# A change to a kernel

A Trainium2 kernel in raw Bass. Each change is traced through the code before it is run; then its result is given, and at the end why.

## The inputs

From the reference program:

~~~python
D_MODEL = 1024
BATCH = 1
SEQ = 256
DEPTH = 2
CHUNK = 64
N_MIXERS = 2
N_CONV_LAYERS = (DEPTH + 1) // 2
N_MLA_LAYERS = DEPTH // 2
CONV_WIDTH = 31
MLA_HEADS = 8
MLA_NOPE = 128
MLA_ROPE = 64
MLA_V = 128
MLA_Q_RANK = 384
MLA_KV_RANK = 256
ROPE_THETA = 10000.0
Q_BLOCK = 128
PEER_HEADS = 8
PEER_N_KEYS = 128
PEER_N_EXPERTS = PEER_N_KEYS * PEER_N_KEYS
PEER_D_QUERY = 256
PEER_TOPK = 16
PEER_TOKEN_BLOCK = 128
LN_EPS = 1e-5
RMS_EPS = 1e-6
DEEPNORM_ALPHA = (2 * DEPTH) ** 0.25
DEEPNORM_BETA = (8 * DEPTH) ** -0.25
kernel_name = 'hybrid_conv_mla_peer_deepnorm'
_drawn_inputs = setup_inputs
def setup_inputs(seed: int = 0) -> dict:
    key = jax.random.key(seed)
    ks = jax.random.split(key, 32)
    f32 = jnp.float32
    D, L, Lc, Lm = D_MODEL, DEPTH, N_CONV_LAYERS, N_MLA_LAYERS
    nrm = lambda k, shape, s: jax.random.normal(k, shape, f32) * s
    gain = lambda k, shape: 1.0 + 0.02 * jax.random.normal(k, shape, f32)
    x = jax.random.normal(ks[0], (BATCH, SEQ, D), f32)
    offsets = jax.random.randint(ks[1], (BATCH, 1), 0, 4096, dtype=jnp.int32)
    positions = offsets + jnp.arange(SEQ, dtype=jnp.int32)[None, :]
    return {
        'x': x,
        'positions': positions,
        'conv_w_in': nrm(ks[2], (Lc, D, 2 * D), D ** -0.5),
        'conv_b_in': nrm(ks[3], (Lc, 2 * D), 0.02),
        'conv_w_dw': nrm(ks[4], (Lc, CONV_WIDTH, D), CONV_WIDTH ** -0.5),
        'conv_b_dw': nrm(ks[5], (Lc, D), 0.02),
        'conv_ln_g': gain(ks[6], (Lc, D)),
        'conv_ln_b': nrm(ks[7], (Lc, D), 0.02),
        'conv_w_out': nrm(ks[8], (Lc, D, D), D ** -0.5 * DEEPNORM_BETA),
        'conv_b_out': nrm(ks[9], (Lc, D), 0.02),
        'mla_w_in': nrm(ks[10], (Lm, D, MLA_Q_RANK + MLA_KV_RANK + MLA_ROPE), D ** -0.5),
        'mla_q_norm': gain(ks[11], (Lm, MLA_Q_RANK)),
        'mla_kv_norm': gain(ks[12], (Lm, MLA_KV_RANK)),
        'mla_w_uq': nrm(ks[13], (Lm, MLA_Q_RANK, MLA_HEADS * (MLA_NOPE + MLA_ROPE)), MLA_Q_RANK ** -0.5),
        'mla_w_uk': nrm(ks[14], (Lm, MLA_KV_RANK, MLA_HEADS * MLA_NOPE), MLA_KV_RANK ** -0.5),
        'mla_w_uv': nrm(ks[15], (Lm, MLA_KV_RANK, MLA_HEADS * MLA_V), MLA_KV_RANK ** -0.5 * DEEPNORM_BETA),
        'mla_w_out': nrm(ks[16], (Lm, MLA_HEADS * MLA_V, D), (MLA_HEADS * MLA_V) ** -0.5 * DEEPNORM_BETA),
        'peer_w_q': nrm(ks[17], (L, D, PEER_HEADS * PEER_D_QUERY), D ** -0.5),
        'peer_sub_keys': nrm(ks[18], (L, 2, PEER_N_KEYS, PEER_D_QUERY // 2), (PEER_D_QUERY // 2) ** -0.5),
        'peer_u': nrm(ks[19], (L, PEER_N_EXPERTS, D), D ** -0.5),
        'peer_v': nrm(ks[20], (L, PEER_N_EXPERTS, D), DEEPNORM_BETA),
        'ln1_g': gain(ks[21], (L, D)),
        'ln1_b': nrm(ks[22], (L, D), 0.02),
        'ln2_g': gain(ks[23], (L, D)),
        'ln2_b': nrm(ks[24], (L, D), 0.02),
    }
def setup_inputs(seed=0):
    import zlib
    import numpy as np
    out = dict(_drawn_inputs(seed))
    spreads = {}
    factors = {'mla_q_norm': 8.0, 'mla_kv_norm': 8.0}
    for name, (base, spread) in spreads.items():
        noise = np.random.default_rng([zlib.crc32(name.encode()), seed]).standard_normal(out[name].shape)
        drawn = base * np.exp(spread * noise) if base else spread * noise
        out[name] = __import__('jax').numpy.asarray(drawn.astype(out[name].dtype))
    for name, factor in factors.items():
        out[name] = (out[name] * factor).astype(out[name].dtype)
    return out
~~~

## The kernel

This version passes the check below. Parts that the changes do not touch are left out, as marked.

~~~python
from contextlib import ExitStack
import concourse.bass as bass
from concourse import mybir
F32 = mybir.dt.float32
F32R = mybir.dt.float32r
F16 = mybir.dt.float16
I32 = mybir.dt.int32
U32 = mybir.dt.uint32
ACT = mybir.ActivationFunctionType
ALU = mybir.AluOpType
AX = mybir.AxisListType
P = 128
D = 1024
T = 256
HALVES = T // P
KD = D // P
DEPTH = 2
ALPHA = float((2 * DEPTH) ** 0.25)
LN_EPS = 1e-5
RMS_EPS = 1e-6
TAPS = 31
PAD = TAPS - 1
ROW = PAD + T + 2
HEADS = 8
NOPE, ROPE = 128, 64
Q_RANK, KV_RANK = 384, 256
KQ, KKV = Q_RANK // P, KV_RANK // P
CHUNK = 64
SCALE = float((NOPE + ROPE) ** -0.5)
MASKED = -1e30
PH = 8
NKEYS = 128
TOPK = 16
HP = 2 * PH
LOWEST = -3.0e38
RING = 3
SPLIT = 80
BATCH = 8
BATCHES = T // BATCH
ROUNDS = BATCHES // 2
WIDTHS = [(0, SPLIT), (SPLIT, NKEYS)]
GATE_SCALE = 2.0 ** 15
assert RING * ROUNDS == NKEYS - SPLIT
STREAM = [("conv_in", 2 * KD), ("conv_out", KD), ("wq0", HP), ("u0", NKEYS), ("v0", NKEYS),
          ("mla_in", KQ + KKV + 2), ("mla_out", KD), ("wq1", HP), ("u1", NKEYS), ("v1", NKEYS)]
FIRST, BLOCKS = {}, {}
_g = 0
for _name, _n in STREAM:
    FIRST[_name], BLOCKS[_name] = _g, _n
    _g += _n
TOTAL = _g
LOW_BY = []
_cuts = [(0, "pool"), (FIRST["conv_out"] + RING, "vector")]
for _l in range(DEPTH):
    _cuts += [(FIRST[f"wq{_l}"], "pool"), (FIRST[f"wq{_l}"] + RING, "vector")]
    _cuts += [(FIRST[f"u{_l}"] + RING, "pool"), (FIRST[f"v{_l}"] + RING * (ROUNDS + 1), "vector")]
    if _l == 0:
        _cuts += [(FIRST["mla_in"], "pool")]
_made = {"pool": 0, "vector": 0}
for _i, (_a, _who) in enumerate(_cuts):
    _b = _cuts[_i + 1][0] if _i + 1 < len(_cuts) else TOTAL
    LOW_BY.append((_a, _b, _who, _made[_who]))
    _made[_who] += _b - _a
PROJECTED = {"conv_in": 0, "wq0": 2 * KD, "u0": 2 * KD + HP, "mla_in": 2 * KD + HP + NKEYS}
PROJECTED["wq1"] = PROJECTED["mla_in"] + BLOCKS["mla_in"]
PROJECTED["u1"] = PROJECTED["wq1"] + HP
PARTS = 2
PART = KD // PARTS
SPLITS_BEFORE = [PARTS + KD + HALVES * PARTS * _n for _n in range(2 * DEPTH - 1)]
C_BIN, C_BDW, C_LNG, C_LNB, C_TAPS = 0, 2 * KD, 3 * KD, 4 * KD, 5 * KD
CONV_COLS = 5 * KD + KD * TAPS
M_QN, M_KVN, M_FREQ = 0, KQ, KQ + KKV
MLA_COLS = KQ + KKV + 1
LN_ROWS = [3, 2, 2, 2]
def low_parts(a, b):
    for lo, hi, who, made in LOW_BY:
        if max(a, lo) < min(b, hi):
            yield max(a, lo), min(b, hi), who, made - lo
def in_threes(eng, a, b, body):
    rounds = (b - a) // RING
    if rounds >= 2:
        with eng.Fori(0, rounds) as i:
            for r in range(RING):
                body(i, a + r)
        a += RING * rounds
    for g in range(a, b):
        body(0, g)
def in_rounds(eng, a, rounds, body):
    for r in range(RING):
        body(0, 0, a + r, r)
    with eng.Fori(0, rounds - 2) as i:
        for r in range(RING):
            body(i, 1, a + RING + r, r)
    for r in range(RING):
        body(0, rounds - 1, a + RING * (rounds - 1) + r, r)
def program(nc, x_rows, x_cols, positions, conv_par, mla_par, ln_par, keys, w_uq, w_uk, w_uv,
            blocks, out):
    with ExitStack() as ctx:
        def sb(name, shape, dtype=F32):
            return ctx.enter_context(nc.sbuf_tensor(name, shape, dtype))
        def sem(name):
            return ctx.enter_context(nc.semaphore(name))
        big = sb("big", [P, NKEYS, T])
        raw = sb("raw", [P, RING, D])
        high = sb("high", [P, RING, D], F32R)
        low = sb("low", [P, RING, D], F32R)
        xT_high = sb("xT_high", [P, KD, T], F32R)
        xT_low = sb("xT_low", [P, KD, T], F32R)
        x = sb("x", [P, HALVES, D])
        aux = sb("aux", [P, 3 * D])
        iota = sb("iota", [P, P])
        ident = sb("ident", [P, P])
        ones = sb("ones", [P, P])
        chosenT = sb("chosenT", [P, 4, T], F16)
        iota_b = sb("iota_b", [P, P * BATCH], F16)
        onehot2 = sb("onehot2", [P, P * BATCH], F16)
        warm = sb("warm", [P, 1])
        stats = sb("stats", [P, 64])
        work = ctx.enter_context(nc.psum_tensor("work", [P, 4, 512], F32))
        y = ctx.enter_context(nc.psum_tensor("y", [P, 4, 512], F32))
        def room(slot, width, dtype=None):
            flat = big[:].rearrange("p b t -> p (b t)")[:, slot * T:slot * T + width]
            return flat if dtype is None else flat.bitcast(dtype)
        xT_in = room(0, KD * T).rearrange("p (k t) -> p k t", k=KD)
        conv_p = room(8, CONV_COLS)
        value = room(44, KD * T).rearrange("p (k t) -> p k t", k=KD)
        value_gate = room(52, KD * T).rearrange("p (k t) -> p k t", k=KD)
        padded = room(14, KD * ROW).rearrange("p (k t) -> p k t", k=KD)
        conv = room(24, KD * T).rearrange("p (k t) -> p k t", k=KD)
        squares = room(32, KD * T).rearrange("p (k t) -> p k t", k=KD)
        mean_c, var_c, std_c, rstd_c = (room(40 + n, T) for n in range(4))
        keysT = room(73, 2 * NKEYS).rearrange("p (s n) -> p s n", s=2)
        queryT = room(112, HP * T).rearrange("p (j t) -> p j t", j=HP)
        scores = room(96, HALVES * HP * NKEYS).rearrange("p (j n) -> p j n", n=NKEYS)
        top_v = room(80, HALVES * HP * TOPK)
        top_i = room(82, HALVES * HP * TOPK)
        cand_v = room(84, HALVES * PH * TOPK)
        cand_i = room(85, HALVES * PH * TOPK, U32)
        rank1_u, rank2_u = room(86, T, U32), room(87, T, U32)
        rank1, rank2 = room(88, T), room(89, T)
        sel_v = [room(90, TOPK), room(90, 2 * TOPK)[:, TOPK:]]
        sel_i = [room(91, TOPK, U32), room(91, 2 * TOPK, U32)[:, TOPK:]]
        row_a, row_b = [room(92, T), room(86, T)], [room(93, T), room(87, T)]
        gate_sum = room(94, HALVES * PH)
        gate_inv = room(95, HALVES * PH)
        match = room(96, PH * TOPK * TOPK)
        picked = room(104, PH * TOPK * TOPK)
        onehots = aux[:].bitcast(F16).rearrange("p (s q n) -> p s q n", s=2, q=3)
        chosen = aux[:, 16 * P:16 * P + 3 * T].rearrange("p (q t) -> p q t", q=3)
        latent = room(0, (KQ + KKV) * T).rearrange("p (k t) -> p k t", t=T)
        k_rot = room(5, 2 * T).rearrange("p (s t) -> p s t", s=2)
        lat_sq = room(7, (KQ + KKV) * T).rearrange("p (k t) -> p k t", t=T)
        pos_i = room(12, T, I32)
        angle, turns, turns_hi, turns_lo = (room(13 + n, T) for n in range(4))
        spare = room(17, T)
        cosT, sinT = room(18, T), room(19, T)
        rms = room(20, 2 * T).rearrange("p (s t) -> p s t", s=2)
        latent_n = room(22, (KQ + KKV) * T).rearrange("p (k t) -> p k t", t=T)
        k_turned = room(27, 2 * T).rearrange("p (s t) -> p s t", s=2)
        mla_p = room(29, MLA_COLS)
        mask = room(30, 3 * P)
        queries = room(32, 12 * T).rearrange("p (j t) -> p j t", t=T)
        q_turned = room(44, 4 * T).rearrange("p (j t) -> p j t", t=T)
        turn_tmp = room(48, 2 * T).rearrange("p (s t) -> p s t", s=2)
        keys_n = room(50, HEADS * T).rearrange("p (j t) -> p j t", t=T)
        values = room(58, HALVES * D).rearrange("p (h n) -> p h n", n=D)
        probs = room(66, 2 * 3 * P).rearrange("p (s n) -> p s n", s=2)
        probsT = room(69, 2 * 3 * P).rearrange("p (s n) -> p s n", s=2)
        att_st = room(72, 64)
        uq_w = room(74, 12 * KQ * P).rearrange("p (j k c) -> p j k c", k=KQ, c=P)
        uk_w = room(92, HEADS * KKV * P).rearrange("p (j k c) -> p j k c", k=KKV, c=P)
        uv_w = room(100, KKV * D).rearrange("p (k n) -> p k n", n=D)
        k_masked = room(108, 4 * 2 * T).rearrange("p (q s t) -> p q s t", q=4, s=2)
        landed = [sem(f"block_landed_{s}") for s in range(RING)]
        high_made = sem("high_made")
        low_made = {"pool": sem("low_made_by_pool"), "vector": sem("low_made_by_vector")}
        block_used = sem("block_used")
        emptied = sem("emptied")
        xT_in_ok = [sem(f"xT_input_in_{part}") for part in range(PARTS)]
        conv_par_in = sem("conv_parameters_in")
        keys_in = sem("keys_in")
        x_in = sem("x_in")
        ln_in = [sem(f"ln_rows_in_{n}") for n in range(2 * DEPTH)]
        mla_in = sem("mla_weights_in")
        consts = sem("constants_made")
        pool_fill = sem("pool_fill")
        a_high = sem("a_high_made")
        a_low = sem("a_low_made")
# ... lines 189 to 208 left out
        score_ok = sem("scores_copied")
        expo_in = sem("gates_centred")
        expo_ok = sem("gates_exponentiated")
        chosen_ok = sem("experts_chosen")
        chosen_mm = sem("chosen_transposed")
        chosenT_ok = sem("chosen_copied")
# ... lines 215 to 240 left out
        waits_taken = sem("waits_taken")
        def g_of(i, c):
            return i * RING + c
        def wait_apart(eng, semaphore, value):
            eng.wait_ge(semaphore, value)
            if not isinstance(value, int):
                eng.sem_inc(waits_taken, 1)
        def batches_before(layer, phase):
            return (2 * layer + phase) * BATCHES
        def token_parts(rows):
            return rows.rearrange("p (i t) -> p t i", t=BATCH)
        def spread_banks(phase, b):
            lo, hi = WIDTHS[phase]
            if phase == 0:
                bank = y[:, 2 * (b % 2):2 * (b % 2) + 2, 0:(hi - lo) * BATCH // 2]
            else:
                bank = work[:, b % 2:b % 2 + 1, 0:(hi - lo) * BATCH]
            return bank.rearrange("p u (t b) -> p u t b", b=hi - lo)
# ... lines 259 to 261 left out
        def _(sp):
            def load(name, i, c):
                slot = c % RING
                src = blocks[name[:-1] if name[-1] in "01" else name]
                at = i * RING + (c - FIRST[name])
                if name[-1] in "01":
                    src = src[int(name[-1])]
                sp.dma_start(raw[:, slot, :],
                             src[bass.ds(at, 1)].rearrange("o p c -> p (o c)")).then_inc(landed[slot], 16)
# ... lines 271 to 278 left out
            for name, _ in STREAM:
                a = max(FIRST[name], RING)
                for lo, hi, who, offset in low_parts(a - RING, end_of[name] - RING):
                    def one(i, c):
                        wait_apart(sp, high_made, g_of(i, c - RING + 1))
                        wait_apart(sp, low_made[who], g_of(i, c - RING + 1 + offset))
                        load(name, i, c)
                    in_threes(sp, lo + RING, hi + RING, one)
            for h in range(HALVES):
                sp.wait_ge(x_ready, 2 * (2 * DEPTH - 1) + h + 1)
                sp.dma_start(out[h], x[:, h, :]).then_inc(out_ok, 16)
            sp.wait_ge(out_ok, 16 * HALVES)
        def make_low(eng, ops, who, i, c):
            slot = c % RING
            eng.wait_ge(high_made, g_of(i, c + 1))
            ops.tensor_tensor(low[:, slot, :], raw[:, slot, :], high[:, slot, :].bitcast(F32),
                              ALU.subtract).then_inc(low_made[who], 1)
        @block.gpsimd
        def _(pool):
            def low_stage(a, b):
                in_threes(pool, a, b, lambda i, c: make_low(pool, nc.gpsimd, "pool", i, c))
            nc.gpsimd.iota(iota[:], [[1, P]], base=0, channel_multiplier=0,
                           allow_small_or_imprecise_dtypes=True).then_inc(consts, 1)
# ... lines 302 to 320 left out
        def _(pe):
            def wait_low(who, offset, i, c):
                pe.wait_ge(low_made[who], g_of(i, c + 1 + offset))
            def project_block(name, who, offset, i, c, splits=None):
                first = FIRST[name]
                wait_low(who, offset, i, c)
                if not (c < first + RING):
                    pe.wait_ge(emptied, g_of(i, c - RING + 1 - first + PROJECTED[name]))
                s = c % RING
                for k in range(KD):
# ... lines 331 to 333 left out
                    for n, (w, m) in enumerate(((high, xT_high), (high, xT_low), (low, xT_high))):
                        mm = nc.tensor.matmul(work[:, s, 0:T], w[:, s, cols], m[:, k, :],
                                              start=(k == 0 and n == 0),
                                              stop=(k == KD - 1 and n == 2))
                mm.then_inc(block_used, 1)
            def project(name, blocks=None, splits=None, skip=0):
                first = FIRST[name]
                for lo, hi, who, offset in low_parts(first + skip, first + (blocks or BLOCKS[name])):
                    def one(i, c):
                        project_block(name, who, offset, i, c)
                    head = min(hi, first + RING)
                    for g in range(lo, head):
                        project_block(name, who, offset, 0, g, splits if g == first else None)
                    in_threes(pe, max(lo, head), hi, one)
            def combine_block(a_slot, s, start, stop, halves=range(HALVES)):
                for h in halves:
                    rows = slice(h * P, (h + 1) * P)
                    for n, (a, v) in enumerate(((xT_high, high), (xT_high, low), (xT_low, high))):
                        for m in range(2):
                            mm = nc.tensor.matmul(y[:, 2 * h + m, :], a[:, a_slot, rows],
                                                  v[:, s, m * 512:(m + 1) * 512],
                                                  start=(start and n == 0), stop=(stop and n == 2))
                if HALVES - 1 in halves:
                    mm.then_inc(block_used, 1)
                return mm
            def combine_last(a_slots, g0):
                for h in range(HALVES):
                    for n in range(RING):
                        mm = combine_block(a_slots[n], (g0 + n) % RING, False, n == RING - 1, (h,))
                    if h == 0:
                        mm.then_inc(y_half, 1)
            def combine_all(name, wait_chunk):
                last = end_of[name] - RING
                for lo, hi, who, offset in low_parts(FIRST[name], end_of[name]):
                    for g in range(lo, hi):
                        wait_low(who, offset, 0, g)
                        t = g - FIRST[name]
                        wait_chunk(t)
                        if g < last:
                            combine_block(t, g % RING, t == 0, False)
                combine_last(range(KD - RING, KD), last)
            def column_sums(bank, col, src, chunks):
                for n, k in enumerate(chunks):
                    mm = nc.tensor.matmul(work[:, bank, col:col + T], ones[:], src[:, k, :],
                                          start=(n == 0), stop=(n == len(chunks) - 1))
                return mm
            def turn_x(n):
                for h in range(HALVES):
                    pe.wait_ge(x_ready, HALVES * n + h + 1)
                    for k in range(KD):
                        mm = nc.tensor.transpose(work[:, 2 * h + k // 4, (k % 4) * P:(k % 4 + 1) * P],
                                                 x[:, h, k * P:(k + 1) * P], ident[:])
                        if k % PART == PART - 1:
                            mm.then_inc(x_turned, 1)
            def wait_xT(n):
                pe.wait_ge(xT_hi_ok, n)
                pe.wait_ge(xT_lo_ok, n)
            project("conv_in", splits=1)
            pe.wait_ge(consts, 4)
            def chunk_sum(col, src, k):
                return nc.tensor.matmul(work[:, 3, col:col + T], ones[:], src[:, k, :],
                                        start=(k == 0), stop=(k == KD - 1))
# ... lines 396 to 405 left out
            for layer in range(DEPTH):
# ... lines 407 to 450 left out
                    def att_out(h):
                        pe.wait_ge(att_p, h + 1)
                        if h >= 1:
                            pe.wait_ge(att_c, h)
                        for q in range(3):
                            mm = nc.tensor.transpose(work[:, 2, q * P:(q + 1) * P],
                                                     probs[:, h % 2, q * P:(q + 1) * P], ident[:])
                        mm.then_inc(att_t, 1)
                    def att_mix(h):
                        pe.wait_ge(att_c, h + 1)
                        if h >= 1:
                            pe.wait_ge(att_l, h)
                        for q, key, start, stop in ((0, 0, True, True), (1, 0, True, False), (1, 1, False, True)):
                            mm = nc.tensor.matmul(work[:, 3, q * P:(q + 1) * P],
                                                  values[:, key, h * P:(h + 1) * P],
                                                  probsT[:, h % 2, (q + key) * P:(q + key + 1) * P],
                                                  start=start, stop=stop)
                        mm.then_inc(att_o, 1)
# ... lines 469 to 493 left out
                for h in range(HALVES):
                    for j in range(HP):
# ... lines 496 to 500 left out
                        if j % 4 == 3:
                            mm.then_inc(score_mm, 1)
                project(f"u{layer}", SPLIT)
                pe.wait_ge(chosen_ok, layer + 1)
                for q in range(3):
                    for h in range(HALVES):
# ... lines 507 to 510 left out
                def spread(phase, i, n, q):
# ... lines 512 to 517 left out
                    per_bank = BATCH // banks.shape[1]
                    one = token_parts(onehots[:, q, 0, 0:(hi - lo) * BATCH])
                    for t in range(BATCH):
                        for part in range(2):
                            mm = nc.tensor.matmul(banks[:, t // per_bank, t % per_bank, :],
                                                  token_parts(onehots[:, q, 1 + part, :])[:, t, :],
                                                  one[:, t, :], start=(part == 0), stop=(part == 1))
                    mm.then_inc(spread_ok, 1)
                (_, _, who, offset), = low_parts(FIRST[f"u{layer}"] + SPLIT, end_of[f"u{layer}"])
                def project_round(i, n, c, r):
                    project_block(f"u{layer}", who, offset, i, c)
                    if r == RING - 1:
                        spread(0, i, n, 0)
                        spread(0, i, n, 1)
                in_rounds(pe, FIRST[f"u{layer}"] + SPLIT, ROUNDS, project_round)
                pe.wait_ge(emptied, PROJECTED[f"u{layer}"] + NKEYS)
                pe.wait_ge(gated, batches_before(layer, 1))
                v = f"v{layer}"
                first = FIRST[v]
                def gathered(start, stop, who, offset, i, c):
                    wait_low(who, offset, i, c)
                    pe.wait_ge(a_low, g_of(i, c + 1 - first + NKEYS * layer))
                    combine_block(c % RING, c % RING, start, stop)
                phase_1 = first + RING * ROUNDS
                (_, _, who, offset), = low_parts(first, phase_1)
                def combine_round(i, n, c, r):
                    gathered(c == first, False, who, offset, i, c)
                    if r == RING - 1:
                        spread(1, i, n, 0)
                        spread(1, i, n, 1)
                in_rounds(pe, first, ROUNDS, combine_round)
                last = end_of[v] - RING
                for lo, hi, who, offset in low_parts(phase_1, end_of[v]):
                    in_threes(pe, lo, min(hi, last), lambda i, c: gathered(False, False, who, offset, i, c))
                wait_low(who, offset, 0, end_of[v] - 1)
                pe.wait_ge(a_low, NKEYS * (layer + 1))
                combine_last([g % RING for g in range(last, last + RING)], last)
                if layer + 1 < DEPTH:
                    turn_x(2 * layer + 1)
        @block.scalar
        def _(act):
            A = nc.scalar.activation
            def make_high(i, c):
                slot = c % RING
                act.wait_ge(landed[slot], i * 16 + 16 * (c // RING + 1))
                if c >= RING:
                    act.wait_ge(block_used, g_of(i, c - RING + 1))
                A(high[:, slot, :], raw[:, slot, :], ACT.Copy).then_inc(high_made, 1)
            def project(name, empty, first=0):
                g0 = FIRST[name]
                def one(i, c):
                    act.wait_ge(block_used, g_of(i, c + 1))
                    make_high(i, c + RING)
                    empty(i, c - g0, c % RING)
                in_threes(act, g0 + first, end_of[name], one)
            def ln_rows(n):
                for r in range(LN_ROWS[n]):
                    act.dma_start(aux[:, r * D:(r + 1) * D],
                                  ln_par[n, r:r + 1, :].to_broadcast([P, D])).then_inc(ln_in[n], 16)
            def std(n, next_blocks=()):
                A(warm[:], ones[:, 0:1], ACT.Sqrt)
                for h in range(HALVES):
                    if h > 0:
                        for g in next_blocks:
                            make_high(0, g)
                    act.wait_ge(var_ok, HALVES * n + h + 1)
                    A(stats[:, 30 + h:31 + h], stats[:, 28 + h:29 + h], ACT.Sqrt).then_inc(std_ok, 1)
            def split_xT(n):
                for h in range(HALVES):
                    for part in range(PARTS):
                        act.wait_ge(x_turned, PARTS * (HALVES * n + h) + part + 1)
                        A(xT_high[:, PART * part:PART * (part + 1), h * P:(h + 1) * P],
                          work[:, 2 * h + part, :].rearrange("p (k t) -> p k t", t=P),
                          ACT.Copy).then_inc(xT_hi_ok, 1)
            act.wait_ge(xT_in_ok[0], 16)
            for part in range(PARTS):
                if part > 0:
                    make_high(0, 0)
                    act.wait_ge(xT_in_ok[part], 16)
                ks = slice(PART * part, PART * (part + 1))
                A(xT_high[:, ks, :], xT_in[:, ks, :], ACT.Copy).then_inc(xT_hi_ok, 1)
            for g in range(1, RING):
                make_high(0, g)
            act.wait_ge(conv_par_in, 16)
            for t in range(2 * KD):
                if t == RING:
                    for h in range(HALVES):
                        act.dma_start(x[:, h, :], x_rows[h]).then_inc(x_in, 16)
                    ln_rows(0)
                    act.dma_start(keysT, keys[0]).then_inc(keys_in, 16)
                act.wait_ge(block_used, t + 1)
                chunk, gate = t // 2, t % 2
                bias = conv_p[:, C_BIN + gate * KD + chunk:C_BIN + gate * KD + chunk + 1]
                dst = value_gate if gate else value
                A(dst[:, chunk, :], work[:, t % RING, 0:T], ACT.Sigmoid if gate else ACT.Identity,
                  bias=bias).then_inc(emptied, 1)
                make_high(0, t + RING)
            for k in range(KD):
                act.wait_ge(mean_ok, k + 1)
                A(squares[:, k, :], conv[:, k, :], ACT.Square).then_inc(sq_ok, 1)
            act.wait_ge(cvar_ok, 1)
            A(std_c, var_c, ACT.Sqrt).then_inc(cstd_ok, 1)
            for k in range(KD + 1):
                if k < KD:
                    act.wait_ge(norm_ok, k + 1)
                    A(squares[:, k, :], conv[:, k, :], ACT.Silu,
                      bias=conv_p[:, C_LNB + k:C_LNB + k + 1],
                      scale=conv_p[:, C_LNG + k:C_LNG + k + 1]).then_inc(silu_ok, 1)
                if k > 0:
                    act.wait_ge(silu_ok, k)
                    A(xT_high[:, k - 1, :], squares[:, k - 1, :], ACT.Copy).then_inc(xT_hi_ok, 1)
            in_threes(act, FIRST["conv_out"], end_of["conv_out"] - RING,
                      lambda i, c: make_high(i, c + RING))
            for layer in range(DEPTH):
                if layer == 1:
                    act.wait_ge(block_used, end_of["v0"])
                    for dst, src in ((mla_p, mla_par), (uq_w, w_uq), (uk_w, w_uk), (uv_w, w_uv)):
                        act.dma_start(dst, src).then_inc(mla_in, 16)
                    act.dma_start(keysT, keys[1]).then_inc(keys_in, 16)
                    act.dma_start(pos_i, positions.to_broadcast([P, T])).then_inc(mla_in, 16)
                    act.wait_ge(x_ready, HALVES * 2)
                    ln_rows(2)
                    split_xT(1)
                    def empty(i, t, bank):
                        dst = latent[:, t, :] if t < KQ + KKV else k_rot[:, t - KQ - KKV, :]
                        A(dst, work[:, bank, 0:T], ACT.Copy).then_inc(emptied, 1)
                    g0 = FIRST["mla_in"]
                    for t in range(BLOCKS["mla_in"]):
                        if t == BLOCKS["mla_in"] - 1:
                            A(warm[:], ones[:, 0:1], ACT.Sqrt)
                            act.wait_ge(rms_var, 1)
                            A(rms[:], rms[:], ACT.Sqrt).then_inc(rms_std, 1)
                        act.wait_ge(block_used, g0 + t + 1)
                        empty(0, t, (g0 + t) % RING)
                        if t == KQ + KKV - 1:
                            act.wait_ge(emptied, PROJECTED["mla_in"] + t + 1)
                            A(lat_sq[:], latent[:], ACT.Square).then_inc(lat_sq_ok, 1)
                        make_high(0, g0 + t + RING)
                    act.wait_ge(ang_ok, 1)
                    A(sinT, angle, ACT.Sin)
                    A(cosT, turns, ACT.Sin).then_inc(trig_ok, 1)
                    for j in range(12 + HEADS):
                        act.wait_ge(small_mm, j + 1)
                        dst = queries[:, j, :] if j < 12 else keys_n[:, j - 12, :]
                        A(dst, work[:, j % 4, 0:T], ACT.Copy).then_inc(small_ok, 1)
                    def exps(h):
                        act.wait_ge(att_m, h + 1)
                        for q in range(HALVES):
                            cols = slice(q * P, q * P + (q + 1) * P)
                            n = 4 * (h % 2) + q
                            mm = A(probs[:, h % 2, cols], probs[:, h % 2, cols], ACT.Exp,
                                   bias=att_st[:, n:n + 1], scale=SCALE,
                                   accum_out=att_st[:, 8 + n:9 + n])
                        mm.then_inc(att_e, 1)
                    def emptyo(h):
                        act.wait_ge(att_o, h + 1)
                        A(xT_high[:, h, :], work[:, 3, 0:T],
                          ACT.Copy).then_inc(att_h, 1)
                    exps(0)
                    for h in range(HEADS):
                        if h + 1 < HEADS:
                            exps(h + 1)
                        emptyo(h)
                        if 1 <= h and h - 1 + RING < KD:
                            make_high(0, FIRST["mla_out"] + h - 1 + RING)
                std(2 * layer, range(FIRST[f"wq{layer}"], FIRST[f"wq{layer}"] + RING))
                split_xT(2 * layer)
                project(f"wq{layer}", lambda i, t, bank: A(
                    queryT[:, bass.ds(i * RING + t, 1), :].rearrange("p o t -> p (o t)"),
                    work[:, bank, 0:T], ACT.Copy).then_inc(emptied, 1))
                for n in range(HALVES * HP // 4):
                    act.wait_ge(score_mm, 8 * layer + n + 1)
                    A(scores[:, 4 * n:4 * n + 4, :].rearrange("p j n -> p (j n)"), y[:, n % 4, :],
                      ACT.Copy).then_inc(score_ok, 1)
                def gelu(i, t, bank):
                    A(big[:, bass.ds(i * RING + t, 1), :].rearrange("p o t -> p (o t)"),
                      work[:, bank, 0:T], ACT.Gelu).then_inc(emptied, 1)
                u0 = FIRST[f"u{layer}"]
                for part in range(2):
                    a, b = ((u0, u0 + SPLIT), (u0 + SPLIT, u0 + NKEYS))[part]
                    def one(i, c):
                        act.wait_ge(block_used, g_of(i, c + 1))
                        make_high(i, c + RING)
                        gelu(i, c - u0, c % RING)
                    in_threes(act, a, b, one)
                    if part == 0:
                        act.wait_ge(expo_in, layer + 1)
                        A(cand_v, cand_v, ACT.Exp).then_inc(expo_ok, 1)
                        act.wait_ge(chosen_ok, layer + 1)
                v0 = FIRST[f"v{layer}"]
                act.wait_ge(gated, batches_before(layer, 1))
                def a_hi(i, c):
                    A(xT_high[:, c % RING, :],
                      big[:, bass.ds(i * RING + (c - v0), 1), :].rearrange("p o t -> p (o t)"),
                      ACT.Copy).then_inc(a_high, 1)
                for g in range(v0, v0 + RING):
                    a_hi(0, g)
                def one_v(i, c):
                    act.wait_ge(block_used, g_of(i, c + 1))
                    a_hi(i, c + RING)
                    make_high(i, c + RING)
                in_threes(act, v0, v0 + SPLIT - RING, one_v)
                act.wait_ge(gated, batches_before(layer, 2))
                ln_rows(2 * layer + 1)
                in_threes(act, v0 + SPLIT - RING, v0 + NKEYS - RING, one_v)
                std(2 * layer + 1, range(FIRST["mla_in"], FIRST["mla_in"] + RING)
                    if layer + 1 < DEPTH else ())
        @block.vector
        def _(dve):
            V = nc.vector
            count = [0]
            def step(ins):
                count[0] += 1
                ins.then_inc(v_step, 1)
                dve.wait_ge(v_step, count[0])
            def step_before(ins):
                count[0] += 1
                ins.then_inc(v_step, 1)
                if count[0] > 1:
                    dve.wait_ge(v_step, count[0] - 1)
            def low_stage(a, b):
                in_threes(dve, a, b, lambda i, c: make_low(dve, V, "vector", i, c))
            def layer_norm(n, end, bias_in=False):
                dve.wait_ge(ln_in[n], 16 * LN_ROWS[n])
                for h in range(HALVES):
                    xs = x[:, h, :]
                    if h == 0:
                        dve.wait_ge(y_half, n + 1)
                    else:
                        dve.wait_ge(block_used, end)
                    ys = y[:, 2 * h:2 * h + 2, :].rearrange("p b n -> p (b n)")
                    if bias_in:
                        step(V.tensor_tensor(xs, xs, ys, ALU.add))
                    else:
                        step(V.scalar_tensor_tensor(xs, xs, ALPHA, ys, ALU.mult, ALU.add))
                    V.bn_stats(stats[:, 12 * h:12 * h + 6], xs[:, 0:512])
                    step(V.bn_stats(stats[:, 12 * h + 6:12 * h + 12], xs[:, 512:1024]))
                    step(V.bn_aggr(stats[:, 24 + 2 * h:26 + 2 * h], stats[:, 12 * h:12 * h + 12]))
                    V.tensor_scalar(stats[:, 28 + h:29 + h], stats[:, 25 + 2 * h:26 + 2 * h], LN_EPS,
                                    None, ALU.add).then_inc(var_ok, 1)
                    step(V.scalar_tensor_tensor(xs, xs, stats[:, 24 + 2 * h:25 + 2 * h], aux[:, 0:D],
                                                ALU.subtract, ALU.mult))
                    dve.wait_ge(std_ok, HALVES * n + h + 1)
                    step(V.reciprocal(stats[:, 32 + h:33 + h], stats[:, 30 + h:31 + h]))
                    V.scalar_tensor_tensor(xs, xs, stats[:, 32 + h:33 + h], aux[:, D:2 * D],
                                           ALU.mult, ALU.add).then_inc(x_ready, 1)
            def split_xT(n):
                for h in range(HALVES):
                    for part in range(PARTS):
                        dve.wait_ge(xT_hi_ok, SPLITS_BEFORE[n] + PARTS * h + part + 1)
                        at = (slice(None), slice(PART * part, PART * (part + 1)), slice(h * P, (h + 1) * P))
                        V.tensor_tensor(xT_low[at],
                                        work[:, 2 * h + part, :].rearrange("p (k t) -> p k t", t=P),
                                        xT_high[at].bitcast(F32), ALU.subtract).then_inc(xT_lo_ok, 1)
            def select(layer):
                dve.wait_ge(score_ok, 8 * (layer + 1))
                steps = 7
                before = layer * steps * HALVES * (HP + PH)
                def top16(i, before, width, fill, values, indices):
                    def did(ins, k, lane):
                        ins.then_inc(v_loop, 1)
                        n = 2 * k + lane
                        if n > 0:
                            wait_apart(dve, v_loop, i * (2 * steps) + (before + n))
                    for k in range(steps):
                        for lane in range(2):
                            ra, rb = row_a[lane][:, 0:width], row_b[lane][:, 0:width]
                            sv, si = sel_v[lane], sel_i[lane]
                            at = bass.ds(i * 2 * TOPK + lane * TOPK, TOPK)
                            if k == 0:
                                did(fill(ra, i, lane), k, lane)
                            elif k == 1:
                                did(V.max(sv[:, 0:8], ra), k, lane)
                            elif k == 2:
                                V.max_index(si[:, 0:8], sv[:, 0:8], ra)
                                did(V.match_replace(rb, sv[:, 0:8], ra, LOWEST), k, lane)
                            elif k == 3:
                                did(V.max(sv[:, 8:16], rb), k, lane)
                            elif k == 4:
                                did(V.max_index(si[:, 8:16], sv[:, 8:16], rb), k, lane)
                            elif k == 5:
                                did(V.tensor_copy(values[:, at], sv), k, lane)
                            else:
                                did(V.tensor_copy(indices[:, at], si), k, lane)
                def side_scores(ra, i, lane):
                    return V.tensor_copy(
                        ra, scores[:, bass.ds(i * 2 + lane, 1), :].rearrange("p o n -> p (o n)"))
                def sums(ra, i, lane):
                    at = i * 4 * TOPK + lane * 2 * TOPK
                    return V.tensor_tensor(ra.rearrange("p (a b) -> p a b", b=TOPK),
                                           top_v[:, bass.ds(at, TOPK)].unsqueeze(2)
                                           .to_broadcast([P, TOPK, TOPK]),
                                           top_v[:, bass.ds(at + TOPK, TOPK)].unsqueeze(1)
                                           .to_broadcast([P, TOPK, TOPK]), ALU.add)
                with dve.Fori(0, HALVES * HP // 2) as i:
                    top16(i, before, NKEYS, side_scores, top_v, top_i)
                before += steps * HALVES * HP
                dve.wait_ge(v_loop, before)
                with dve.Fori(0, HALVES * PH // 2) as i:
                    top16(i, before, TOPK * TOPK, sums, cand_v, cand_i)
                before += steps * HALVES * PH
                dve.wait_ge(v_loop, before)
                cv = cand_v.rearrange("p (j k) -> p j k", k=TOPK)
                shape = [P, HALVES * PH, TOPK]
                step(V.tensor_copy(gate_inv, cv[:, :, 0]))
                V.tensor_tensor(cv, cv, gate_inv.unsqueeze(2).to_broadcast(shape),
                                ALU.subtract).then_inc(expo_in, 1)
                V.tensor_scalar(rank1_u, cand_i, 4, None, ALU.logical_shift_right)
                step(V.tensor_scalar(rank2_u, cand_i, TOPK - 1, None, ALU.bitwise_and))
                V.tensor_copy(rank1, rank1_u)
                step(V.tensor_copy(rank2, rank2_u))
                m4 = match.rearrange("p (h k i) -> p h k i", k=TOPK, i=TOPK)
                p4 = picked.rearrange("p (h k i) -> p h k i", k=TOPK, i=TOPK)
                full = [P, PH, TOPK, TOPK]
                for h in range(HALVES):
                    for side, rank in ((0, rank1), (1, rank2)):
                        rk = rank[:, h * P:(h + 1) * P].rearrange("p (h k) -> p h k", k=TOPK)
                        ids = top_i[:, h * HP * TOPK:(h + 1) * HP * TOPK].rearrange(
                            "p (h s i) -> p h s i", s=2, i=TOPK)[:, :, side, :]
                        step(V.tensor_tensor(match.rearrange("p (k i) -> p k i", i=TOPK),
                                             rank[:, h * P:(h + 1) * P].unsqueeze(2)
                                             .to_broadcast([P, P, TOPK]),
                                             iota[:, 0:TOPK].unsqueeze(1).to_broadcast([P, P, TOPK]),
                                             ALU.is_equal))
                        step(V.tensor_tensor(p4, m4, ids.unsqueeze(2).to_broadcast(full), ALU.mult))
                        step(V.tensor_reduce(chosen[:, side, h * P:(h + 1) * P],
                                             picked.rearrange("p (k i) -> p k i", i=TOPK),
                                             AX.X, ALU.add))
                dve.wait_ge(expo_ok, layer + 1)
                step(V.tensor_reduce(gate_sum, cv, AX.X, ALU.add))
                step(V.reciprocal(gate_inv, gate_sum))
                V.tensor_tensor(chosen[:, 2, :].rearrange("p (j k) -> p j k", k=TOPK), cv,
                                gate_inv.unsqueeze(2).to_broadcast(shape),
                                ALU.mult).then_inc(chosen_ok, 1)
            def make_onehots(layer, phase, i, b):
                lo, hi = WIDTHS[phase]
                def equal(dst, q, lo, hi):
                    return V.tensor_tensor(
                        dst.rearrange("p (i t) -> p i t", t=BATCH),
                        iota_b[:, lo * BATCH:hi * BATCH].rearrange("p (i t) -> p i t", t=BATCH),
                        of_tokens(q, hi - lo), ALU.is_equal)
                def of_tokens(q, width):
                    return chosenT[:, q, bass.ds(i * 2 * BATCH + b * BATCH, BATCH)].unsqueeze(
                        1).to_broadcast([P, width, BATCH])
                before = batches_before(layer, phase) + b
                equal(onehots[:, b % 2, 0, 0:(hi - lo) * BATCH], 0, lo, hi)
                if before > 0:
                    dve.wait_ge(hots_ok, i * 2 + before)
                equal(onehot2[:], 1, 0, NKEYS).then_inc(hot2_ok, 1)
                dve.wait_ge(hot2_ok, i * 2 + (before + 1))
                for part in range(2):
                    last = V.tensor_tensor(
                        onehots[:, b % 2, 1 + part, :].rearrange("p (i t) -> p i t", t=BATCH),
                        onehot2[:].rearrange("p (i t) -> p i t", t=BATCH),
                        of_tokens(2 + part, NKEYS), ALU.mult)
                last.then_inc(hots_ok, 1)
            def gate(layer, phase, i, b):
                lo, hi = WIDTHS[phase]
                dve.wait_ge(spread_ok, i * 2 + (batches_before(layer, phase) + b + 1))
                banks = spread_banks(phase, b)
                hid = big[:, lo:hi, bass.ds(i * 2 * BATCH + b * BATCH, BATCH)].rearrange(
                    "p b (u t) -> p u t b", u=banks.shape[1])
                V.scalar_tensor_tensor(hid, banks, 1.0 / GATE_SCALE, hid, ALU.mult,
                                       ALU.mult).then_inc(gated, 1)
            def gate_round(layer, phase, i, n):
                for q in range(2):
                    gate(layer, phase, i, 2 * n + q)
                    if n < ROUNDS - 1:
                        make_onehots(layer, phase, i, 2 * (n + 1) + q)
            def gate_low_blocks(layer):
# ... lines 888 to 893 left out
                for b in range(2):
                    make_onehots(layer, 0, 0, b)
                dve.wait_ge(emptied, PROJECTED[f"u{layer}"] + SPLIT)
                gate_round(layer, 0, 0, 0)
                with dve.Fori(0, ROUNDS - 2) as i:
                    gate_round(layer, 0, i, 1)
                gate_round(layer, 0, 0, ROUNDS - 1)
            def gate_and_combine(layer):
                v0 = FIRST[f"v{layer}"]
                def a_lo(i, c):
                    dve.wait_ge(a_high, g_of(i, c - v0 + NKEYS * layer + 1))
                    V.tensor_tensor(xT_low[:, c % RING, :],
                                    big[:, bass.ds(i * RING + (c - v0), 1), :].rearrange("p o t -> p (o t)"),
                                    xT_high[:, c % RING, :].bitcast(F32),
                                    ALU.subtract).then_inc(a_low, 1)
                for g in range(v0, v0 + RING):
                    a_lo(0, g)
                for b in range(2):
                    make_onehots(layer, 1, 0, b)
                dve.wait_ge(emptied, PROJECTED[f"u{layer}"] + NKEYS)
                def round_(i, n, c, r):
                    a_lo(i, c)
                    if r == RING - 1:
                        gate_round(layer, 1, i, n)
                in_rounds(dve, v0 + RING, ROUNDS, round_)
                def one(i, c):
                    a_lo(i, c)
                    make_low(dve, V, "vector", i, c)
                in_threes(dve, v0 + RING * (ROUNDS + 1), end_of[f"v{layer}"], one)
            for part in range(PARTS):
                ks = slice(PART * part, PART * (part + 1))
# ... lines 925 to 1012 left out
                    def turn(dst, src, n):
                        for s in range(n):
                            a, b = src[:, 2 * s, :], src[:, 2 * s + 1, :]
                            V.tensor_tensor(turn_tmp[:, 0, :], b, sinT, ALU.mult)
                            V.tensor_tensor(turn_tmp[:, 1, :], a, sinT, ALU.mult)
                            V.tensor_tensor(dst[:, 2 * s, :], a, cosT, ALU.mult)
                            step(V.tensor_tensor(dst[:, 2 * s + 1, :], b, cosT, ALU.mult))
                            V.tensor_tensor(dst[:, 2 * s, :], dst[:, 2 * s, :], turn_tmp[:, 0, :],
                                            ALU.subtract)
                            step(V.tensor_tensor(dst[:, 2 * s + 1, :], dst[:, 2 * s + 1, :],
                                                 turn_tmp[:, 1, :], ALU.add))
# ... lines 1024 to 1037 left out
                    def maxima(h):
                        dve.wait_ge(att_s, h + 1)
                        if h >= 2:
                            dve.wait_ge(att_t, h - 1)
                        step(V.tensor_tensor(probs[:, h % 2, :], work[:, h % 2, 0:3 * P], mask, ALU.add))
                        n = 4 * (h % 2)
                        V.tensor_reduce(att_st[:, 20:21], probs[:, h % 2, 0:P], AX.X, ALU.max)
                        step(V.tensor_reduce(att_st[:, 21:22], probs[:, h % 2, P:3 * P], AX.X, ALU.max))
                        V.tensor_scalar(att_st[:, n:n + 2], att_st[:, 20:22], -SCALE, None,
                                        ALU.mult).then_inc(att_m, 1)
                    def normalise(h):
                        dve.wait_ge(att_e, h + 1)
                        n = 4 * (h % 2)
                        step(V.reciprocal(att_st[:, 24:26], att_st[:, 8 + n:10 + n]))
                        V.tensor_scalar(probs[:, h % 2, 0:P], probs[:, h % 2, 0:P], att_st[:, 24:25],
                                        None, ALU.mult)
                        V.tensor_scalar(probs[:, h % 2, P:3 * P], probs[:, h % 2, P:3 * P],
                                        att_st[:, 25:26], None, ALU.mult).then_inc(att_p, 1)
                    def copies(h):
                        dve.wait_ge(att_t, h + 1)
                        if h >= 2:
                            dve.wait_ge(att_o, h - 1)
                        V.tensor_copy(probsT[:, h % 2, :], work[:, 2, 0:3 * P]).then_inc(att_c, 1)
                    def out_low(h):
                        dve.wait_ge(att_h, h + 1)
                        V.tensor_tensor(xT_low[:, h, :], work[:, 3, 0:T],
                                        xT_high[:, h, :].bitcast(F32), ALU.subtract).then_inc(att_l, 1)
# ... lines 1065 to 1080 left out
def _two_pi_parts():
    import math
    parts, rest = [6.28125], 2 * math.pi - 6.28125
    for _ in range(2):
        scale = 2.0 ** (10 - math.floor(math.log2(rest)))
        parts.append(math.floor(rest * scale) / scale)
        rest -= parts[-1]
    return parts + [rest]
TWO_PI_PARTS = _two_pi_parts()
def kernel(x, positions, conv_w_in, conv_b_in, conv_w_dw, conv_b_dw, conv_ln_g, conv_ln_b,
# ... lines 1091 to 1103 left out
    def stationary(w):
        n = w.shape[1] // P
        return w.reshape(KD, P, n, P).transpose(2, 1, 0, 3).reshape(n, P, KD * P)
    def per_channel(v):
        return v.reshape(-1, P).T
# ... lines 1109 to 1118 left out
    mla_in = stationary(np.concatenate(
        [w[:, :r0], np.tile(w[:, r0:r0 + half], 4), np.tile(w[:, r0 + half:r0 + ROPE], 4)], axis=1))
# ... lines 1121 to 1129 left out
    mla_par = np.concatenate([per_channel(arr["mla_q_norm"][0]), per_channel(arr["mla_kv_norm"][0]),
                              np.tile(freq, 4)[:, None]], axis=1)
    ln_par = np.stack([np.stack([arr["ln1_g"][0], arr["ln1_b"][0], arr["conv_b_out"][0]]),
                       np.stack([arr["ln2_g"][0], arr["ln2_b"][0], arr["ln2_b"][0]]),
                       np.stack([arr["ln1_g"][1], arr["ln1_b"][1], arr["ln1_b"][1]]),
                       np.stack([arr["ln2_g"][1], arr["ln2_b"][1], arr["ln2_b"][1]])])
    experts = NKEYS * NKEYS
    ins = {
        "x_rows": xr.reshape(HALVES, P, D),
# ... lines 1139 to 1156 left out
    aps = {k: nc.dram_tensor(k, v.shape, mybir.dt.from_np(v.dtype), kind="ExternalInput").ap()
           for k, v in ins.items()}
    out = nc.dram_tensor("out", (HALVES, P, D), F32, kind="ExternalOutput").ap()
# ... lines 1160 to 1165 left out
~~~

## The check

Each version is built for the chip and then run in the instruction-level simulator with its race detector on. The run must end, and the outputs must be finite and agree with the reference within bounds. A version can fail by a data race, a semaphore race, a deadlock, NaN or inf, wrong values, a read of memory that it has not written, or a refusal by the build. The simulator fills memory that was never written with NaN and refuses most reads of bytes that still belong to an earlier tile.

## Change 1, to the kernel above

~~~diff
--- before.py
+++ after.py
@@ -693,17 +693,20 @@
                     A(big[:, bass.ds(i * RING + t, 1), :].rearrange("p o t -> p (o t)"),
                       work[:, bank, 0:T], ACT.Gelu).then_inc(emptied, 1)
                 u0 = FIRST[f"u{layer}"]
+                def split_after(i, c):
+                    act.wait_ge(block_used, g_of(i, c + 1))
+                    make_high(i, c + RING)
+                def one(i, c):
+                    gelu(i, c - u0, c % RING)
+                    split_after(i, c + 1)
+                split_after(0, u0)
                 for part in range(2):
-                    a, b = ((u0, u0 + SPLIT), (u0 + SPLIT, u0 + NKEYS))[part]
-                    def one(i, c):
-                        act.wait_ge(block_used, g_of(i, c + 1))
-                        make_high(i, c + RING)
-                        gelu(i, c - u0, c % RING)
-                    in_threes(act, a, b, one)
+                    in_threes(act, *((u0, u0 + SPLIT), (u0 + SPLIT, u0 + NKEYS - 1))[part], one)
                     if part == 0:
                         act.wait_ge(expo_in, layer + 1)
                         A(cand_v, cand_v, ACT.Exp).then_inc(expo_ok, 1)
                         act.wait_ge(chosen_ok, layer + 1)
+                gelu(0, NKEYS - 1, (u0 + NKEYS - 1) % RING)
                 v0 = FIRST[f"v{layer}"]
                 act.wait_ge(gated, batches_before(layer, 1))
                 def a_hi(i, c):
~~~

### Trace

1. The diff is one hunk in the `act` stream, inside the per-layer loop.
 - New `split_after(i, c)`: waits `block_used` for block c, then `make_high(i, c + RING)`, which touches `raw`, `high`, `landed`, `high_made`.
 - `one(i, c)` becomes `gelu(i, c - u0, c % RING)` followed by `split_after(i, c + 1)`. It touches `work` bank c % 3, `big` slot c - u0, and `emptied`.
 - `split_after(0, u0)` is issued once before the parts.
 - The ranges become (u0, u0+80) and (u0+80, u0+127).
 - The block under `if part == 0` is unchanged: `expo_in`, the Exp of `cand_v`, `expo_ok`, `chosen_ok`.
 - A trailing `gelu(0, NKEYS - 1, ...)` follows the parts.

2. The prologue. `split_after(0, u0)` waits `block_used >= u0 + 1`, then runs `make_high(0, u0 + 3)`. The `project` for `wq` ended with `make_high` of block u0 + 2, because its last c is u0 - 1 and it makes c + 3. The sequence of high blocks continues without a gap or a repeat. Inside `make_high`, the wait `block_used >= c - RING + 1` with c = u0 + 3 is again u0 + 1. This closes.

3. First trips. For block u0: `gelu` reads `work` bank u0 % 3 into `big` slot 0. Does it still wait for the matmul that wrote the bank? Its own wait is gone from `one`, but the prologue has already waited `block_used >= u0 + 1` on the same engine. Then `split_after(0, u0+1)` waits u0 + 2 and makes high u0 + 4. For block u0 + 1, the wait u0 + 2 precedes its `gelu`. So each `gelu` of block c follows a wait for c + 1, placed one body earlier.

4. A middle trip, inside the loop. `in_threes` over 80 blocks gives `rounds = 26`, covering 78 blocks, and then u0+78 and u0+79 as a tail. At i = 10, r = 2, the block is u0 + 32. `gelu` gets t = 2, so its slot is 10*3 + 2 = 32. `split_after(10, u0+3)` waits `g_of(10, u0+4)` = u0 + 34 and calls `make_high(10, u0+6)`, which is block u0 + 36. Its landed wait is `i * 16 + 16 * (c // RING + 1)`, with slot (u0+6) % 3 equal to (u0+36) % 3. The indices hold.

5. Can the PE proceed in this middle range, where ACT now empties a bank before splitting the next block? Block g needs `emptied` for g - 3 and both the high and low parts of g. At the moment ACT waits for block u0+33 to be used, high blocks through u0+35 have been made and `gelu` has run through u0+32. The PE needs `emptied` only through u0+30 for block u0+33. The low part comes from a Pool or Vector stream that waits for `high_made` on blocks already made. Nothing circles in this range.

6. The end of part 0. The tail block is c = u0 + 79. The body runs `gelu(0, 79, ...)`, then `split_after(0, u0 + 80)`, whose first line is `act.wait_ge(block_used, g_of(i, c + 1))`, that is `block_used >= u0 + 81`. Before the change, the last wait in this part was for u0 + 80. Which instruction supplies increment u0 + 81?

7. The PE stream: `project(f"u{layer}", SPLIT)` covers blocks u0 to u0+79, and each ends in `mm.then_inc(block_used, 1)`. The semaphore rises once per stream block, as `act.wait_ge(block_used, end_of["v0"])` also counts. After this call its value is u0 + 80. The next PE line is `pe.wait_ge(chosen_ok, layer + 1)`. Block u0+80 is projected only later, in `in_rounds(pe, FIRST[f"u{layer}"] + SPLIT, ROUNDS, project_round)`. A wait in the PE stream holds the instructions behind it.

8. Could `chosen_ok` come without ACT passing its wait? In `select`, the only increment of `chosen_ok` is on the multiply into `chosen[:, 2, :]`. Before it stands `dve.wait_ge(expo_ok, layer + 1)`. The only increment of `expo_ok` is ACT's `A(cand_v, cand_v, ACT.Exp).then_inc(expo_ok, 1)`, which stands after the part 0 `in_threes` call, and so behind the wait for u0 + 81.

9. Could the left-out lines supply one more `block_used`? The transposes after `chosen_ok` are partly left out, but they lie behind the PE's own wait and cannot help. The left-out lines of `project_block` lie in the middle of its loop. An additional increment there or earlier would put every later count out of step with the block numbers: `act.wait_ge(block_used, t + 1)` and `dve.wait_ge(block_used, end)` take those numbers as exact.

10. With real numbers for layer 0: the blocks before u0 are 16 + 8 + 16 = 40, so u0 = 40. The PE stops at `block_used = 120`, waiting `chosen_ok >= 1`. ACT waits `block_used >= 121`. DVE waits `expo_ok >= 1`. The cycle is ACT on PE, PE on DVE, DVE on ACT. It does not depend on timing. The Trainium skill's page on debugging hangs names an unsatisfiable set of semaphore waits as a usual cause of a kernel-level hang.

11. The rest of the hunk. Part 1 covers 47 blocks: 15 rounds of three from u0+80, then u0+125 and u0+126. The last body waits `block_used >= u0 + 128` and makes high u0 + 130, which is v0 + 2. The trailing `gelu` of slot 127 is therefore preceded by its wait, and `emptied` still gains 128 per layer. The names `one` and `split_after` are defined before use, and the later `one_v` is separate. This part would balance if reached.

12. Is another failure met before the stop? Up to `gelu` of block 79, each `work` bank read follows its `block_used` wait, and each `high` write follows the use of block c - 3. The `big` slots written are 0 to 79, the same set as before the change, and `select`'s scratch from slot 80 up is not reached. No new unordered access appears ahead of the stop.

13. Weighing: the one fault found is certain on every schedule and arises in layer 0. Moving the split of block c + 1 behind `gelu` of block c carries ACT's wait across the Exp handshake at block 80. The forecast is a deadlock among ACT, PE and DVE.

Verdict before the run: it deadlocks (chance of passing: 2 in 100).

### Result

The version deadlocked.

~~~text
DeadlockException: Deadlock detected!
simulate(): machine quiescent with 30 timeline(s) still parked — deadlock:
  core 0 I-1860: parked on SemWait { wait: SyncWait { sync_type: semaphore, id: 145, ant_name: Some("experts_chosen"), wait_mode: sem_ge_imm, wait_value: Some(1), wait_reg: None }, receive_overhead_ns: 29 }
  core 0 I-320: parked on SemWait { wait: SyncWait { sync_type: semaphore, id: 103, ant_name: Some("high_made"), wait_mode: sem_ge_reg, wait_value: None, wait_reg: Some("SP_tmp_317") }, receive_overhead_ns: 0 }
  core 0 I-4850: parked on SemWait { wait: SyncWait { sync_type: semaphore, id: 106, ant_name: Some("block_used"), wait_mode: sem_ge_imm, wait_value: Some(121), wait_reg: None }, receive_overhead_ns: 4 }
  core 0 I-6562: parked on SemWait { wait: SyncWait { sync_type: semaphore, id: 144, ant_name: Some("gates_exponentiated"), wait_mode: sem_ge_imm, wait_value: Some(1), wait_reg: None }, receive_overhead_ns: 7 }
[cut]
~~~

## Why change 1 failed

Another version passed the same check. Against the failing version:

~~~diff
--- before.py
+++ after.py
@@ -35,6 +35,7 @@
 LOWEST = -3.0e38
 RING = 3
 SPLIT = 80
+EXP_AT = 66
 BATCH = 8
 BATCHES = T // BATCH
 ROUNDS = BATCHES // 2
@@ -692,20 +693,22 @@
                 def gelu(i, t, bank):
                     A(big[:, bass.ds(i * RING + t, 1), :].rearrange("p o t -> p (o t)"),
                       work[:, bank, 0:T], ACT.Gelu).then_inc(emptied, 1)
-                u0 = FIRST[f"u{layer}"]
                 def split_after(i, c):
                     act.wait_ge(block_used, g_of(i, c + 1))
                     make_high(i, c + RING)
                 def one(i, c):
                     gelu(i, c - u0, c % RING)
                     split_after(i, c + 1)
+                u0 = FIRST[f"u{layer}"]
                 split_after(0, u0)
-                for part in range(2):
-                    in_threes(act, *((u0, u0 + SPLIT), (u0 + SPLIT, u0 + NKEYS - 1))[part], one)
-                    if part == 0:
-                        act.wait_ge(expo_in, layer + 1)
-                        A(cand_v, cand_v, ACT.Exp).then_inc(expo_ok, 1)
-                        act.wait_ge(chosen_ok, layer + 1)
+                in_threes(act, u0, u0 + EXP_AT, one)
+                act.wait_ge(expo_in, layer + 1)
+                A(cand_v, cand_v, ACT.Exp).then_inc(expo_ok, 1)
+                in_threes(act, u0 + EXP_AT, u0 + SPLIT - 1, one)
+                gelu(0, SPLIT - 1, (u0 + SPLIT - 1) % RING)
+                act.wait_ge(chosen_ok, layer + 1)
+                split_after(0, u0 + SPLIT)
+                in_threes(act, u0 + SPLIT, u0 + NKEYS - 1, one)
                 gelu(0, NKEYS - 1, (u0 + NKEYS - 1) % RING)
                 v0 = FIRST[f"v{layer}"]
                 act.wait_ge(gated, batches_before(layer, 1))
~~~

The body `one` now ends in `split_after(i, c + 1)`, so the first part's last trip, block u0 + 79, waits for `block_used` to reach u0 + 81. In layer 0, u0 = 16 + 8 + 16 = 40, so ACT waits for 121, as I-4850 shows. PE has finished `project(f"u{layer}", SPLIT)` with the count at 120 and stands at `pe.wait_ge(chosen_ok, layer + 1)` (likely I-1860). Block u0 + 80 comes behind that wait. DVE raises `chosen_ok` only after `dve.wait_ge(expo_ok, layer + 1)` (I-6562), and the Exp that raises `expo_ok` stands on ACT behind the wait for 121. SP's `high_made` wait (I-320) likely only follows from ACT's stop.

The rule comes from the code: a wait holds what its own stream issues later, so these three waits form a cycle.

The repair issues `A(cand_v, cand_v, ACT.Exp)` after `in_threes(act, u0, u0 + EXP_AT, one)`. It also ends the first part at `SPLIT - 1` and puts `split_after(0, u0 + SPLIT)` behind the `chosen_ok` wait. Either the early Exp or the later split breaks this cycle by the code; each alone is not run. It is a cure, since the waits can now be met.

A chip would hang too: the debugging page names an unsatisfiable set of semaphore waits as a usual cause.

The trace in hindsight. The right cause was reached. Steps 6 to 10 decided it: the tail body waits for u0 + 81, while PE stops at u0 + 80 behind `chosen_ok`. Recounted: 26 rounds cover 78 blocks, u0 = 40, PE's count 120, ACT's wait 121, and part 1 has 47 blocks. 

Step 9 met the left-out lines of `project_block` and the chosen transposes; the unmet wait for 121 settles that the `project_block` lines add no increment, while the transposes lie behind PE's own unmet wait and were not reached. Step 12's claim that nothing fails earlier agrees with the run ending in the deadlock. Step 11's balance after the stop was not run in the failing version, but the passing version keeps the same final `gelu(0, NKEYS - 1, ...)`.

To carry over. When a software-pipelined loop body is made to wait for the next block, check its last trip before every handshake: whether that next block's producer itself waits on something this engine issues only after the loop.
